# A change to a kernel

A Trainium2 kernel in Tile. Each change is traced through the code before it is run; then its result is given, and at the end why.

## The inputs

From the reference program:

~~~python
D_MODEL = 1024
BATCH = 1
SEQ = 1024
DEPTH = 1
D_S5 = 512
S5_GROUP = 16
S5_GROUPS = D_S5 // S5_GROUP
S5_STATE = 64
D_HY = 512
HY_ORDER = 2
HY_SHORT = 3
HY_BANDS = 16
HY_EMB = 1 + 2 * HY_BANDS
HY_HIDDEN = 64
HY_FAST_DECAY = math.log(1e-2) / 0.3
HY_SLOW_DECAY = math.log(1e-2) / 1.5
N_DIRS = 2
N_BRANCH = 2
D_FF = -(-8 * D_MODEL // (3 * 256)) * 256
D_IN = D_S5 + (HY_ORDER + 1) * D_HY + N_BRANCH * D_MODEL
EPS = 1e-6
kernel_name = "hybrid_s5_hyena_gated_encoder_block"
~~~

The reference program's inputs, by name, type and shape:

~~~text
x: float32 [1, 1024, 1024]
c: float32 [1, 1024]
ada_w: float32 [1, 1024, 6144]
ada_b: float32 [1, 6144]
norm1_g: float32 [1, 1024]
norm2_g: float32 [1, 1024]
w_in: float32 [1, 1024, 4096]
s5_lam_re: float32 [1, 2, 32, 64]
s5_lam_im: float32 [1, 2, 32, 64]
s5_log_step: float32 [1, 2, 32]
s5_b_re: float32 [1, 2, 32, 64, 16]
s5_b_im: float32 [1, 2, 32, 64, 16]
s5_c_re: float32 [1, 2, 32, 16, 64]
s5_c_im: float32 [1, 2, 32, 16, 64]
s5_d: float32 [1, 512]
s5_glu_w: float32 [1, 512, 512]
s5_glu_b: float32 [1, 512]
hy_conv_w: float32 [1, 3, 1536]
hy_conv_b: float32 [1, 1536]
hy_ffn_w1: float32 [1, 33, 64]
hy_ffn_b1: float32 [1, 64]
hy_ffn_w2: float32 [1, 64, 64]
hy_ffn_b2: float32 [1, 64]
hy_ffn_w3: float32 [1, 64, 2048]
hy_ffn_b3: float32 [1, 2048]
hy_freq: float32 [1, 64]
hy_decay: float32 [1, 2048]
hy_bias: float32 [1, 2, 512]
w_branch_a: float32 [1, 512, 1024]
w_branch_b: float32 [1, 512, 1024]
w_out: float32 [1, 1024, 1024]
ffn_w_gu: float32 [1, 1024, 5632]
ffn_w_down: float32 [1, 2816, 1024]
final_g: float32 [1024]
~~~

## The kernel

This version passes the check below. Parts that the changes do not touch are left out, as marked.

~~~python
from contextlib import ExitStack
import numpy as np
import concourse.bass as bass
import concourse.tile as tile
from concourse import mybir
F32 = mybir.dt.float32
F32R = mybir.dt.float32r
I32 = mybir.dt.int32
ACTF = mybir.ActivationFunctionType
ALU = mybir.AluOpType
PSUM = bass.MemoryType.PSUM
DRAM = bass.MemoryType.DRAM
L = 1024
P = 128
MAGIC = 12582912.0
TWO_PI = 6.283185307179586
# ... lines 17 to 33 left out
NCONST = M_OFF + 6 * P
def make_constants():
# ... lines 36 to 59 left out
    s1 = s * np.sin(ph) / 1024
# ... lines 61 to 76 left out
    slot = np.concatenate(ts)
# ... lines 78 to 95 left out
def bc(ap):
    return ap.bitcast(F32)
def split(E, src, hi, lo, lo_eng=None):
    E.nc.scalar.copy(hi, src)
    (lo_eng or E.nc.vector).tensor_tensor(out=lo, in0=src, in1=bc(hi), op=ALU.subtract)
def mm3(E, out, lhs, rhs, start, stop, shared=False):
# ... lines 102 to 105 left out
        E.nc.tensor.matmul(out=out, lhsT=lh, rhs=rh, start=first, stop=False, skip_group_check=shared)
        E.nc.tensor.matmul(out=out, lhsT=lh, rhs=rl, start=False, stop=False, skip_group_check=shared)
        E.nc.tensor.matmul(out=out, lhsT=ll, rhs=rh, start=False, stop=last, skip_group_check=shared)
# ... lines 109 to 140 left out
def emit_filters(E):
    nc, d = E.nc, E.d
    hh, hl, ones = E.hh, E.hl, E.ones_r
    with ExitStack() as ctx:
        fp = ctx.enter_context(E.tc.tile_pool(name="flt", bufs=1, reuse_waits="tile"))
        ps = ctx.enter_context(E.tc.tile_pool(name="flt_ps", bufs=2, space=PSUM, reuse_waits="tile"))
        for o in range(2):
            for hf in range(2):
# ... lines 149 to 175 left out
                ET = fp.tile([P, 8, 256], F32, tag="E", name="ET")
# ... lines 177 to 195 left out
                for ft in (7, 6, 4, 5, 0, 1, 2, 3):
                    pt = ps.tile([P, 2, 256], F32, tag="sp", name="sp")
                    spectrum(E, pt, ft, parts)
                    nk = 3 if ft == 7 else 2
                    kt = fp.tile([P, nk, 256], F32, tag="kt", name="kt", bufs=2)
# ... lines 201 to 211 left out
    V, GP = nc.vector, nc.gpsimd
# ... lines 213 to 223 left out
        V.tensor_tensor(out=ze, in0=T[:, 0:4], in1=T[:, 7:3:-1], op=ALU.add)
        zo = T[:, 0:4]
        V.tensor_tensor(out=zo, in0=zo, in1=T[:, 7:3:-1], op=ALU.subtract)
# ... lines 227 to 229 left out
        V.tensor_tensor(out=q, in0=ze[:, 0:2], in1=ze[:, 3:1:-1], op=ALU.add)
        V.tensor_tensor(out=w[:, 0:2], in0=ze[:, 0:2], in1=ze[:, 3:1:-1], op=ALU.subtract)
# ... lines 232 to 236 left out
        V.tensor_tensor(out=q, in0=zo[:, 0:2], in1=zo[:, 3:1:-1], op=ALU.subtract)
        V.tensor_tensor(out=w[:, 1::-1], in0=zo[:, 0:2], in1=zo[:, 3:1:-1], op=ALU.add)
# ... lines 239 to 253 left out
def dft(E, off, n=P):
    return (E.dft_hi[:, off:off + n], E.dft_lo[:, off:off + n])
def spectrum(E, out, ft, parts):
    for i in range(2):
        hi, lo = (t[:, i] for t in parts["odd" if ft < 4 else "even"])
        if ft < 4:
            lhs = [dft(E, A5_OFF + 512 * kt + P * ft) for kt in range(4)]
            rhs = [(hi[:, kt], lo[:, kt]) for kt in range(4)]
        elif ft < 6:
            lhs = [dft(E, A2_OFF + 256 * kt + P * (ft - 4)) for kt in range(2)]
            rhs = [(hi[:, kt], lo[:, kt]) for kt in range(2)]
        else:
            lhs = [dft(E, M_OFF + P * ((A1, D2), (S4, S2))[i][ft - 6])]
            rhs = [(hi[:, ft - 4], lo[:, ft - 4])]
        mm3(E, out[:, i], lhs, rhs, True, True)
def combine_even(E, pool, EA, EB, EC, ES, G, ce, so):
# ... lines 270 to 273 left out
    TT(out=G[:, :, 0], in0=EA, in1=m4, op=ALU.add)
    TT(out=G[:, :, 1], in0=EA, in1=m4, op=ALU.subtract)
    TT(out=ce[:, 0:2], in0=EC, in1=G[:, 0], op=ALU.add)
    TT(out=ce[:, 3:1:-1], in0=G[:, 0], in1=EC, op=ALU.subtract)
    TT(out=so[:, 0:4:2], in0=ES[:, ::-1], in1=G[:, 1], op=ALU.add)
    TT(out=so[:, 3:0:-2], in0=ES[:, ::-1], in1=G[:, 1], op=ALU.subtract)
def combine_odd(E, YC, YS, ce, so, y):
    TT = E.nc.vector.tensor_tensor
    for i in range(2):
        r = slice(2 * i, 2 * i + 2)
        TT(out=ce[:, r], in0=YS[1 - i][:, ::-1], in1=ce[:, r], op=ALU.add)
        TT(out=so[:, r], in0=YC[i], in1=so[:, r], op=ALU.add)
    TT(out=y[:, 0:4], in0=ce, in1=so, op=ALU.add)
# ... lines 287 to 301 stand in the diff
    nc.gpsimd.tensor_tensor(out=Y[:, 1], in0=t1[:, 1], in1=t2[:, 1], op=ALU.subtract)
    if want_raw:
        return Y, None, None
    yh = pool.tile([P, 2, 256], F32R, tag="yh", name="yh", bufs=2)
    yl = pool.tile([P, 2, 256], F32R, tag="yl", name="yl", bufs=2)
    split(E, Y, yh, yl)
    return Y, yh, yl
def inverse_tiles(pool):
    G = pool.tile([P, 2, 2, 256], F32, tag="G", name="G")
# ... lines 311 to 317 stand in the diff
    for ft, bank, mats in ((7, EA, (D2T, S2T)), (6, EB, (A1, S4))):
        _, yh, yl = product(E, pool, ps, parts, o, hf, ft, False)
        for i in range(2):
            mm3(E, bank[:, i], [dft(E, M_OFF + P * mats[i])], [(yh[:, i], yl[:, i])], i == 0, i == 1, True)
    for kt in range(2):
        _, yh, yl = product(E, pool, ps, parts, o, hf, 4 + kt, False)
        for bank, i in ((EC, 0), (ES, 1)):
# ... lines 325 to 331 stand in the diff
        _, yh, yl = product(E, pool, ps, parts, o, hf, kt, False)
        for banks, i in ((YC, 0), (YS, 1)):
            for t in range(4):
                mm3(E, banks[t // 2][:, t % 2], [dft(E, A5_OFF + 512 * kt + P * t)], [(yh[:, i], yl[:, i])],
                    kt == 0 and t % 2 == 0, kt == 3 and t % 2 == 1, True)
    combine_odd(E, YC, YS, ce, so, y)
def conv_ct(E, pool, ps, T, o, hf, gate):
    nc = E.nc
    parts = fold(E, pool, T, T)
    cs = [slice(0, P), slice(P, 2 * P)]
    inv = lambda n: ps.tile([P, 512], F32, tag="inv", name=n, bufs=4)
    EV = [inv("EV0"), inv("EV1")]
    EO = [inv("EO0"), inv("EO1")]
    for ft, off, mats in ((7, 0, (D2T, S2T)), (6, 256, (A1, S4))):
        Y, _, _ = product(E, pool, ps, parts, o, hf, ft, True)
# ... lines 347 to 350 left out
    for kt in range(2):
        _, yh, yl = product(E, pool, ps, parts, o, hf, 4 + kt, False)
        for c in range(2):
            for i in range(2):
                mm3(E, EO[c][:, 256 * i:256 * i + 256], [(yh[:, i, cs[c]], yl[:, i, cs[c]])],
                    [dft(E, A2_OFF + 256 * kt, 256)], kt == 0 and i == 0, kt == 1 and i == 1, True)
    G, ce, so = inverse_tiles(pool)
    v = lambda ap: ap.rearrange("p (a w) -> p a w", w=P)
    for c in range(2):
        ev, eo = v(EV[c]), v(EO[c])
        combine_even(E, pool, ev[:, 0:2], ev[:, 2:4], eo[:, 0:2], eo[:, 2:4],
                     G[:, :, :, cs[c]], ce[:, :, cs[c]], so[:, :, cs[c]])
    YC, YS = [inv("YC0"), inv("YC1")], [inv("YS0"), inv("YS1")]
    for kt in range(4):
        _, yh, yl = product(E, pool, ps, parts, o, hf, kt, False)
        for c in range(2):
# ... lines 367 to 405 stand in the diff
SIN_C = [-1 / 6, 1 / 120, -1 / 5040, 1 / 362880, -1 / 39916800, 1 / 6227020800]
COS_C = [-1 / 2, 1 / 24, -1 / 720, 1 / 40320, -1 / 3628800, 1 / 479001600]
EXP_C = [1 / 2, 1 / 6, 1 / 24, 1 / 120, 1 / 720, 1 / 5040]
def cmul(E, pool, out, a, b, shape, tag, eng=None, conj=False):
    eng = eng or E.nc.vector
# ... lines 411 to 416 left out
def s5_params(E, op, sp, ps):
    nc, d = E.nc, E.d
    V = nc.vector
    G = 32
    n = [0]
    scr = sp.tile([P, 56, G], F32, name="s5scr")
# ... lines 423 to 425 left out
    def ts(a, s1, s2=None, op0=ALU.mult, op1=None, out=None):
        out = new() if out is None else out
        V.tensor_scalar(out=out, in0=a, scalar1=s1, scalar2=s2, op0=op0, op1=op1 or ALU.bypass)
# ... lines 429 to 431 left out
        V.tensor_tensor(out=out, in0=a, in1=b, op=op)
# ... lines 433 to 435 left out
        V.scalar_tensor_tensor(out=out, in0=a, scalar=s, in1=b, op0=op0, op1=op1)
        return out
    def horner(x, coefs):
        acc = ts(x, coefs[-1], coefs[-2], ALU.mult, ALU.add)
        for c in coefs[-3::-1]:
            tt(acc, x, out=acc)
            ts(acc, c, op0=ALU.add, out=acc)
        return acc
# ... lines 444 to 452 left out
        tt(q, r, ALU.add, out=q)
        ts(k, 127.0, 8388608.0, ALU.add, ALU.mult, out=k)
# ... lines 455 to 463 left out
        pt = ps.tile([P, G], F32, tag="tt", name="ptr")
# ... lines 465 to 474 left out
    tt(step, sc, ALU.add, out=step)
# ... lines 476 to 479 left out
    tt(em1, sc, ALU.add, out=em1)
    th = tt(lim, step)
# ... lines 482 to 489 left out
    stt(s, 1.0, h, ALU.add, ALU.mult, out=s)
# ... lines 491 to 496 left out
    are = tt(mag, m2, ALU.subtract)
# ... lines 498 to 500 left out
    tt(den, t, ALU.add, out=den)
# ... lines 502 to 505 left out
    tt(cre, t, ALU.add, out=cre)
# ... lines 507 to 518 left out
    wl = ts(th, 1.0 / TWO_PI)
# ... lines 520 to 543 left out
    cmul(E, sp, eb, ebt, [x.unsqueeze(1).to_broadcast([P, 8, G]) for x in u8], [P, 8, G], "ebm", conj=True)
    keep = op.tile([P, 5, G], F32, name="s5keep")
# ... lines 546 to 548 left out
def emit_s5(E, before):
    nc, d = E.nc, E.d
    V, GP = nc.vector, nc.gpsimd
    f, b = slice(0, 64), slice(64, 128)
    with ExitStack() as ctx:
        op = ctx.enter_context(E.tc.tile_pool(name="s5k", bufs=1, reuse_waits="tile"))
        ps = ctx.enter_context(E.tc.tile_pool(name="s5_ps", bufs=1, space=PSUM, reuse_waits="tile"))
# ... lines 556 to 560 left out
        with E.tc.tile_pool(name="s5p", bufs=1, reuse_waits="tile") as pp:
            coef, r8, wh, wl, ec, eb = s5_params(E, op, pp, ps)
            before()
        sp = ctx.enter_context(E.tc.tile_pool(name="s5", bufs=1, reuse_waits="tile"))
# ... lines 565 to 578 left out
        T = lambda tag, shape=None, bufs=1: sp.tile(shape or [P, 4, P], F32, tag=tag, name=tag, bufs=bufs)
        for q in range(8):
# ... lines 581 to 637 left out
            D = T("D", bufs=2)
# ... lines 639 to 696 left out
    E.ident = cp.tile([P, P], F32, name="ident")
    nc.sync.dma_start(out=E.ident, in_=d["c_ident"])
    E.ones = cp.tile([P, P], F32, name="ones")
# ... lines 700 to 702 left out
    E.tab = cp.tile([P, 64], F32, name="tab")
    nc.sync.dma_start(out=E.tab, in_=d["c_tab"])
    E.dft_hi, E.dft_lo = (E.dft.tile([P, NCONST], F32R, tag=n, name="dft_" + n) for n in ("hi", "lo"))
    nc.gpsimd.dma_start(out=E.dft_hi, in_=d["c_dft_hi"])
    nc.gpsimd.dma_start(out=E.dft_lo, in_=d["c_dft_lo"])
PK_ADA, PK_N1, PK_N2, PK_GB, PK_CW, PK_CB = 0, 48, 56, 64, 68, 104
PF_C, PF_FB, PF_FR = 0, 8, 10
def load_setup(E, fp):
    nc, d = E.nc, E.d
    first = fp.tile([11, P], F32, name="first")
    rows = E.wp.tile([P, P], F32, tag="wf", name="rows", bufs=2)
    nc.vector.memset(rows, 0.0)
    nc.sync.dma_start(out=first[PF_C:PF_C + 8], in_=d["c"].rearrange("a (r p) -> (a r) p", p=P))
    for off, name in ((PF_FB, "hy_ffn_b1"), (PF_FB + 1, "hy_ffn_b2"), (PF_FR, "hy_freq")):
        nc.sync.dma_start(out=first[off:off + 1].rearrange("a (s c) -> a s c", s=2),
                          in_=d[name].unsqueeze(1).to_broadcast([1, 2, 64]))
    for off, n, name in ((PK_ADA, 48, "ada_b"), (PK_N1, 8, "norm1_g"), (PK_N2, 8, "norm2_g"), (PK_GB, 4, "s5_glu_b"),
                         (PK_CB, 12, "hy_conv_b")):
        nc.gpsimd.dma_start(out=rows[off:off + n], in_=d[name].rearrange("a (r p) -> (a r) p", p=P))
    nc.gpsimd.dma_start(out=rows[PK_CW:PK_CW + 36], in_=d["hy_conv_w"][0].rearrange("k (r p) -> (k r) p", p=P))
# ... lines 723 to 728 left out
    for s in range(2):
        r = slice(64 * s, 64 * s + 64)
        nc.sync.dma_start(out=w2[r, r], in_=d["hy_ffn_w2"][0])
    E.rows, E.mlp_in = (first, rows), (feat, w1, w2)
def emit_setup(E, cp):
    nc = E.nc
    E.pf, E.pk = (cp.tile([P, n], F32, name=f"pk{n}") for n in (11, P))
    for rows, out in zip(E.rows, (E.pf, E.pk)):
        n = rows.shape[0]
        pt = E.mm.tile([P, n], F32, tag="mm", name="pkp")
        nc.tensor.transpose(pt, rows, E.ident[0:n, 0:n])
        nc.vector.tensor_copy(out, pt)
    E.cs = cp.tile([P, 8], F32, name="cs")
    nc.scalar.activation(out=E.cs, in_=E.pf[:, PF_C:PF_C + 8], func=ACTF.Silu)
    E.mod = cp.tile([P, 4, 8], F32, name="mod")
def emit_ada(E, pool):
    nc = E.nc
    for q in (2, 4, 3, 5):
        for hf in range(2):
            acc = pool.tile([P, 512], F32, tag="acc", name="acc")
            for k in range(8):
                w = pool.tile([P, 512], F32, tag="aw", name="aw", bufs=2)
                c0 = L * q + 512 * hf
                nc.sync.dma_start(out=w, in_=E.d["ada_w"][0, P * k:P * k + P, c0:c0 + 512])
                if k == 0:
                    nc.vector.tensor_scalar(out=acc, in0=w, scalar1=col(E.cs, 0), scalar2=None, op0=ALU.mult)
                else:
# ... lines 756 to 774 stand in the diff
    for i in range(8):
        nc.tensor.matmul(out=pt[:, i:i + 1], lhsT=acc[:, P * i:P * i + P], rhs=E.ones[:, 0:1], start=True, stop=True)
    nc.vector.tensor_tensor(out=out, in0=pt, in1=E.pk[:, PK_ADA + 8 * q:PK_ADA + 8 * q + 8], op=ALU.add)
    if gain is not None:
        nc.vector.scalar_tensor_tensor(out=out, in0=out, scalar=1.0, in1=gain, op0=ALU.add, op1=ALU.mult)
def mod_rows(E, q, acc, psum, out):
    nc = E.nc
    nc.sync.dma_start(out=out, in_=E.d["ada_b"][:, L * q:L * q + L].to_broadcast([P, L]))
    pt = psum.tile([P, L], F32, tag="mm", name="modr")
    for i in range(2):
        nc.tensor.matmul(out=pt[:, 512 * i:512 * i + 512], lhsT=E.ones, rhs=acc[:, 512 * i:512 * i + 512],
                         start=True, stop=True)
    nc.vector.tensor_tensor(out=out, in0=pt, in1=out, op=ALU.add)
def sum_sq(E, x, junk, out):
    E.nc.scalar.activation(out=junk, in_=x, func=ACTF.Square, accum_out=out)
def inv_rms(E, ss, n=1):
    nc = E.nc
    V = nc.vector
    v, r, w = (ss[:, i * n:i * n + n] for i in range(3))
    V.tensor_scalar(out=v, in0=v, scalar1=1.0 / L, scalar2=1e-6, op0=ALU.mult, op1=ALU.add)
    nc.scalar.activation(out=r, in_=v, func=ACTF.Sqrt)
    V.reciprocal(r, r)
    V.tensor_tensor(out=w, in0=r, in1=r, op=ALU.mult)
    V.tensor_tensor(out=w, in0=w, in1=v, op=ALU.mult)
    V.tensor_scalar(out=w, in0=w, scalar1=-0.5, scalar2=1.5, op0=ALU.mult, op1=ALU.add)
    V.tensor_tensor(out=r, in0=r, in1=w, op=ALU.mult)
    return r
def normalised_T(E, psum, tag, xs, dg, k):
    pt = psum.tile([P, 4, P], F32, tag=tag, name="xT")
    for i in range(4):
        E.nc.tensor.matmul(out=pt[:, i], lhsT=xs[i][:, P * k:P * k + P], rhs=dg[:, i], start=True, stop=True)
# ... lines 806 to 809 left out
        E.nc.vector.tensor_scalar(out=dg[:, i], in0=E.ident, scalar1=col(r, i), scalar2=None, op0=ALU.mult)
    return dg
def load_w(E, ap, kt=8, cols=P, tile=None):
    nc = E.nc
    f = E.wp.tile([P, kt, cols], F32, tag="wf", name="wf", bufs=2)
    nc.sync.dma_start(out=f, in_=ap.rearrange("(k p) n -> p k n", p=P))
    h, l = (tile(i, [P, kt, cols]) if tile else E.wp.tile([P, kt, cols], F32R, tag=t, name=t, bufs=2)
            for i, t in enumerate(("wh", "wl")))
    split(E, f, h, l, nc.gpsimd)
    return h, l
def dense(E, out, w, act, kt):
    mm3(E, out, [(w[0][:, k], w[1][:, k]) for k in range(kt)], [act(k) for k in range(kt)], True, True)
# ... lines 822 to 826 left out
        E.nc.sync.dma_start(out=w, in_=src)
# ... lines 828 to 830 left out
        E.nc.sync.dma_start(out=w[i], in_=src[:, 4 * i:4 * i + 4])
    return lambda k: w[k // 4][:, k % 4]
def emit_mod1(E, ap, ps, first):
    nc = E.nc
    V = nc.vector
    acc = ap.tile([P, L], F32, name="shacc")
# ... lines 837 to 850 left out
    pt = ps.tile([P, 16], F32, tag="mcol", name="mcol")
# ... lines 852 to 855 left out
    V.tensor_tensor(out=E.mod[:, 0:2].rearrange("p a b -> p (a b)"), in0=pt, in1=E.pk[:, PK_ADA:PK_ADA + 16], op=ALU.add)
    V.scalar_tensor_tensor(out=E.mod[:, 1], in0=E.mod[:, 1], scalar=1.0, in1=E.pk[:, PK_N1:PK_N1 + 8],
                           op0=ALU.add, op1=ALU.mult)
def emit_stats1(E):
    ss = E.cp.tile([P, 24], F32, name="ss1")
    E.x8 = []
    room = [E.dft.tile([P, NCONST], F32, tag=n, name="x3") for n in ("hi", "lo")]
# ... lines 863 to 866 left out
            x = E.wp.tile([P, L], F32, tag="wh", name="x", bufs=2)
        E.nc.sync.dma_start(out=x, in_=E.d["x"][0, P * t:P * t + P])
        sum_sq(E, x, E.cv.tile([P, L], F32, tag="cv", name="junk", bufs=3), col(ss, t))
        E.x8.append(x)
    E.r1 = inv_rms(E, ss, 8)
def emit_norm1(E):
    nc = E.nc
    xn = {}
    for th in range(2):
        xs = E.x8[4 * th:4 * th + 4]
        dg = diagonals(E, E.wp, "wl", E.r1[:, 4 * th:4 * th + 4])
        for k in range(8):
            xn[k, th] = E.h1.tile([P, 2, 512], F32, tag=f"k{k}", name="xn")[:, 1] if th else \
                E.h0.tile([P, 512], F32, tag=f"l{k}", name="xn")
            nc.scalar.copy(xn[k, th], normalised_T(E, E.mm, "mm", xs, dg, k))
    for th in range(2):
        for k in range(8):
# ... lines 884 to 886 left out
            if th:
                hl = E.h1.tile([P, 2, 512], F32R, tag=f"k{k}", name=f"hT{k}")
# ... lines 889 to 893 left out
            split(E, h, hi, lo)
            if th == 1:
                nc.sync.dma_start(out=E.hspill[k, 0], in_=bc(hi))
                nc.sync.dma_start(out=E.hspill[k, 1], in_=bc(lo))
def proj(E, c):
    w = load_w(E, E.d["w_in"][0, :, P * c:P * c + P])
    pt = E.mm.tile([P, L], F32, tag="mm", name="pj")
    for th in range(2):
        dense(E, pt[:, 512 * th:512 * th + 512], w, lambda k: E.hT[k, th], 8)
    return pt
def emit_conv(E, ct):
    nc = E.nc
    V = nc.vector
    pt = proj(E, 4 + ct)
    w = [col(E.pk, PK_CW + 12 * k + ct) for k in range(3)]
# ... lines 909 to 911 left out
    nc.scalar.activation(out=a, in_=pt, func=ACTF.Identity, scale=w[1], bias=col(E.pk, PK_CB + ct))
    pt = u
    M, A = ALU.mult, ALU.add
    V.scalar_tensor_tensor(out=a[:, 1:L], in0=pt[:, 0:L - 1], scalar=w[0], in1=a[:, 1:L], op0=M, op1=A)
    if ct >= 8:
        V.scalar_tensor_tensor(out=a[:, 0:L - 1], in0=pt[:, 1:L], scalar=w[2], in1=a[:, 0:L - 1], op0=M, op1=A)
        nc.sync.dma_start(out=E.x2[ct - 8], in_=a)
# ... lines 919 to 921 left out
    V.scalar_tensor_tensor(out=s[:, :, 0], in0=u4[:, :, 1:P + 1], scalar=w[2], in1=a4[:, :, 0:P], op0=M, op1=A)
    V.scalar_tensor_tensor(out=s[:, :, 1, P - 1:0:-1], in0=u4[:, :, P + 1:256], scalar=w[2], in1=a4[:, :, P:255],
                           op0=M, op1=A)
    V.scalar_tensor_tensor(out=s[:, 0:3, 1, 0], in0=u4[:, 1:4, 0], scalar=w[2], in1=a4[:, 0:3, 255], op0=M, op1=A)
    V.tensor_copy(s[:, 3, 1, 0:1], a[:, L - 1:L])
    dst = (E.vT if ct < 4 else E.x1T)[(ct % 4) // 2]
    o = P * (ct % 2)
    for g in range(2):
        tp = E.mm.tile([P, 4, P], F32, tag="mm", name="tp")
# ... lines 931 to 933 left out
        nc.scalar.copy(tt, tp)
        nc.sync.dma_start(out=dst[:, 4 * g:4 * g + 4, o:o + P], in_=tt)
def emit_u(E, ct):
    pt = proj(E, ct)
    u = E.cv.tile([P, 8, P], F32, tag="cv", name="us", bufs=3)
# ... lines 939 to 946 stand in the diff
        E.nc.sync.dma_start(out=E.gates[c], in_=g)
def emit_gates_b(E, psum):
    nc = E.nc
    for th in range(2):
        if th == 1:
            for k in range(8):
                hi = E.h0.tile([P, 512], F32R, tag=f"h{k}", name=f"hT{k}")
                lo = E.h0.tile([P, 512], F32R, tag=f"l{k}", name=f"lT{k}")
# ... lines 955 to 961 stand in the diff
            g = E.gp.tile([P, 512], F32, tag="g", name="g", bufs=2)
            nc.scalar.activation(out=g, in_=pt, func=ACTF.Tanh, scale=0.5)
            nc.sync.dma_start(out=E.gates[c, :, 512 * th:512 * th + 512], in_=g)
def emit_glu(E):
    nc, d = E.nc, E.d
    V = nc.vector
    hb = E.cp.tile([P, 4], F32, name="hb")
    V.tensor_scalar(out=hb, in0=E.pk[:, PK_GB:PK_GB + 4], scalar1=0.5, scalar2=None, op0=ALU.mult)
    nat = lambda ap: ap.rearrange("p (j t) -> p t j", t=8)
    with E.tc.tile_pool(name="glu", bufs=1, reuse_waits="tile") as zp:
        zf = []
        zh, zl = ([zp.tile([P, L], F32R, name=f"z{n}{i}") for i in range(4)] for n in "hl")
        for i in range(4):
            f = zp.tile([P, 8, P], F32, name=f"zf{i}")
# ... lines 976 to 979 left out
            V.tensor_tensor(out=nat(zl[i]), in0=f, in1=nat(bc(zh[i])), op=ALU.subtract)
            zf.append(f)
        for c in range(4):
            w = load_w(E, d["s5_glu_w"][0, :, P * c:P * c + P], 4)
            pt = E.mm.tile([P, L], F32, tag="mm", name="gl")
            for th in range(2):
                r = slice(512 * th, 512 * th + 512)
                dense(E, pt[:, r], w, lambda k: (zh[k][:, r], zl[k][:, r]), 4)
            sg = E.cv.tile([P, L], F32, tag="cv", name="sg", bufs=3)
            nc.scalar.activation(out=sg, in_=pt, func=ACTF.Tanh, bias=col(hb, c), scale=0.5)
            V.scalar_tensor_tensor(out=sg, in0=sg, scalar=1.0, in1=zf[c].rearrange("p t j -> p j t"),
                                   op0=ALU.add, op1=ALU.mult)
            hl = zp.tile([P, 2, L], F32R, tag="za", name="za", bufs=2)
# ... lines 993 to 1042 stand in the diff
                    split(E, f, wh[:, k:k + 4], wl[:, k:k + 4])
                for i in range(4):
                    pt = psum.tile([P, 256], F32, tag="mm", name="wop")
                    r = slice(P * i, P * i + P)
                    mm3(E, pt, [(E.mT[k, th][0][:, r], E.mT[k, th][1][:, r]) for k in range(8)],
                        [(wh[:, k], wl[:, k]) for k in range(8)], True, True)
                    tmp = op.tile([P, 256], F32, tag="tmp", name="tmp", bufs=3)
                    x = x1[4 * th + i][:, cs]
                    V.tensor_tensor(out=tmp, in0=pt, in1=E.g1[:, cs], op=ALU.mult)
                    V.tensor_tensor(out=x, in0=x, in1=tmp, op=ALU.add)
            xs = x1[4 * th:4 * th + 4]
            ss = op.tile([P, 12], F32, tag="ss", name="ss2", bufs=2)
            for i in range(4):
                sum_sq(E, xs[i], op.tile([P, L], F32, tag="junk", name="junk2"), col(ss, i))
            dg = diagonals(E, op, "dg", inv_rms(E, ss, 4))
            for k in range(8):
                pt = normalised_T(E, psum, "mm", xs, dg, k)
                h = op.tile([P, 512], F32, tag="hk", name="hk2", bufs=2)
                nc.scalar.activation(out=h, in_=pt, func=ACTF.Identity, scale=col(E.mod[:, 3], k), bias=col(E.mod[:, 2], k))
                hl = [E.actT.tile([P, 512], F32R, tag="a", name="h2T") for _ in range(2)]
                split(E, h, hl[0], hl[1])
                E.hT[k, th] = hl
FF = 22
def emit_ffn(E, psum, ps2, x1):
    nc, d = E.nc, E.d
    V = nc.vector
    blocks = [(0, 6), (6, 12), (12, 18), (18, 22)]
    with E.tc.tile_pool(name="ffn", bufs=1, reuse_waits="tile") as fp:
        act_tile = lambda k, shape: fp.tile(shape, F32R, tag=f"act{k}", name="act", bufs=6)
        def scaled_add(t, cs, acc):
            tmp = fp.tile([P, 512], F32, tag="tmp", name="tmp", bufs=2)[:, 0:cs.stop - cs.start]
            V.tensor_tensor(out=tmp, in0=acc, in1=E.g2[:, cs], op=ALU.mult)
            V.tensor_tensor(out=x1[t][:, cs], in0=x1[t][:, cs], in1=tmp, op=ALU.add)
        for f0, f1 in blocks:
            act = []
            for f in range(f0, f1):
                pts = []
                for part in range(2):
                    c0 = part * FF * P + f * P
                    w = load_w(E, d["ffn_w_gu"][0, :, c0:c0 + P])
                    pt = psum.tile([P, L], F32, tag="mm", name="gu")
                    for th in range(2):
                        dense(E, pt[:, 512 * th:512 * th + 512], w, lambda k: E.hT[k, th], 8)
                    pts.append(pt)
# ... lines 1087 to 1091 left out
                act.append(a)
            n = f1 - f0
            down = lambda g, m, cs: d["ffn_w_down"][0, (f0 + g) * P:(f0 + g + m) * P, cs]
            if f1 < FF:
                for q in range(4):
                    cs = slice(256 * q, 256 * q + 256)
                    w = []
                    for g in range(0, n, 4):
                        m = min(4, n - g)
                        hl = load_w(E, down(g, m, cs), m, 256)
                        w += [(hl[0][:, i], hl[1][:, i]) for i in range(m)]
                    banks = [ps2.tile([P, 2, 256], F32, tag="dn", name="dn", bufs=4) for _ in range(4)]
                    for i in range(n):
                        for t in range(8):
                            r = slice(P * t, P * t + P)
# ... lines 1107 to 1111 left out
            for half in range(2):
                cs = slice(512 * half, 512 * half + 512)
                w = []
                for g in range(0, n, 2):
                    hl = load_w(E, down(g, 2, cs), 2, 512, act_tile if half else None)
                    w += [(hl[0][:, i], hl[1][:, i]) for i in range(2)]
                for t in range(8):
                    r = slice(P * t, P * t + P)
# ... lines 1120 to 1126 left out
                    sum_sq(E, x1[t], y, col(ss, 0))
                    V.scalar_tensor_tensor(out=y, in0=x1[t], scalar=inv_rms(E, ss), in1=E.fg, op0=ALU.mult, op1=ALU.mult)
                    nc.sync.dma_start(out=d["out"][0, P * t:P * t + P], in_=y)
def hybrid_block(tc, d):
    E = Env()
    E.tc, E.nc, E.d = tc, tc.nc, d
    nc = E.nc
    pool = lambda st, name, **kw: st.enter_context(tc.tile_pool(name=name, bufs=kw.pop("bufs", 1), reuse_waits="tile", **kw))
    with ExitStack() as top:
        dp = top.enter_context(tc.tile_pool(name="dram", bufs=1, space=DRAM))
# ... lines 1137 to 1152 stand in the diff
                E.mm = pool(s2, "mmB", bufs=2, space=PSUM)
                E.h1 = pool(s2, "h1")
                s3 = ExitStack()
                hhp = pool(s3, "hhp", side="right")
                E.hh, E.hl = (hhp.tile([P, L], F32R, name=n) for n in ("hh", "hl"))
                E.ones_r = hhp.tile([P, P], F32R, name="ones_r")
                with ExitStack() as s4:
                    ada1 = pool(s4, "ada1", side="right")
                    mlp = pool(s4, "mlp", side="right")
                    ps = pool(s4, "st_ps", space=PSUM)
# ... lines 1163 to 1167 left out
                    emit_mlp(E, mlp, ps)
                    emit_mod1(E, ada1, ps, first)
# ... lines 1170 to 1173 left out
                s3.close()
# ... lines 1175 to 1177 left out
                for ct in range(4, 12):
                    emit_conv(E, ct)
                emit_gates_a(E)
                emit_glu(E)
                adap = pool(s1, "ada", side="right")
# ... lines 1183 to 1203 stand in the diff
        "s5_b_im", "s5_c_re", "s5_c_im", "s5_d", "s5_glu_w", "s5_glu_b", "hy_conv_w", "hy_conv_b", "hy_ffn_w1",
        "hy_ffn_b1", "hy_ffn_w2", "hy_ffn_b2", "hy_ffn_w3", "hy_ffn_b3", "hy_freq", "hy_decay", "hy_bias",
        "w_branch_a", "w_branch_b", "w_out", "ffn_w_gu", "ffn_w_down", "final_g"]
_OUTS = [((1, 1024, 1024), "float32")]
def kernel(**inputs):
# ... lines 1209 to 1227 left out
~~~

## The check

Each version is built for the chip and then run in the instruction-level simulator with its race detector on. The run must end, and the outputs must be finite and agree with the reference within bounds. A version can fail by a data race, a semaphore race, a deadlock, NaN or inf, wrong values, a read of memory that it has not written, or a refusal by the build. The simulator fills memory that was never written with NaN and refuses most reads of bytes that still belong to an earlier tile. Tile gives a tile its slot at its first write; tiles of one tag take their slots in the order in which the code first writes them, while other ready work may be reordered; a deadlock over slots is found when the kernel is built. The race detector takes semaphore waits and drains, with what follows from them, as order. Queue order serves between TensorE's matmuls and transposes, except in the row-tile case below; on another engine it does not order a compute instruction's write after an earlier compute instruction's read, whatever the distance. It also counts as data races, when nothing orders them, two engines on one PSUM bank and 32-partition quadrant, reads included; two matmuls from different row tiles of one tiling mode into one bank and quadrant; and two Pool instructions in which different Q7 cores both read or both write the same 16 partitions, the cores being counted from each operand's start partition. A wait on an engine's compute instruction covers its earlier compute instructions. Most reads of SBUF or PSUM bytes last written under another tensor's name are refused, padding included.

## Change 1, to the kernel above

~~~diff
--- before.py
+++ after.py
@@ -287,15 +287,20 @@
     TT(out=y[:, 7:3:-1], in0=ce, in1=so, op=ALU.subtract)
 def product(E, pool, ps, parts, o, hf, ft, want_raw):
     nc = E.nc
-    nk = 3 if ft == 7 else 2
-    kt = pool.tile([P, 3, 256], F32, tag="kt", name="kt", bufs=2)
-    nc.sync.dma_start(out=kt[:, 0:nk], in_=E.kspec[o, hf, ft, :, 0:nk])
+    kt = pool.tile([P, 2, 256], F32, tag="kt", name="kt", bufs=2)
+    nc.sync.dma_start(out=kt, in_=E.kspec[o, hf, ft, :, 0:2])
+    if ft == 7:
+        k2 = pool.tile([P, 256], F32, tag="k2", name="k2")
+        nc.sync.dma_start(out=k2, in_=E.kspec[o, hf, ft, :, 2])
     pt = ps.tile([P, 2, 256], F32, tag="sp", name="sp", bufs=2)
     spectrum(E, pt, ft, parts)
-    t1 = pool.tile([P, 2, 256], F32, tag="t1", name="t1")
-    t2 = pool.tile([P, 2, 256], F32, tag="t2", name="t2")
-    kr = kt[:, 0:3:2] if ft == 7 else kt[:, 0:1].to_broadcast([P, 2, 256])
-    nc.vector.tensor_tensor(out=t1, in0=pt, in1=kr, op=ALU.mult)
+    t1 = pool.tile([P, 2, 256], F32, tag="t1", name="t1", bufs=2)
+    t2 = pool.tile([P, 2, 256], F32, tag="t2", name="t2", bufs=2)
+    if ft == 7:
+        nc.vector.tensor_tensor(out=t1[:, 0], in0=pt[:, 0], in1=kt[:, 0], op=ALU.mult)
+        nc.vector.tensor_tensor(out=t1[:, 1], in0=pt[:, 1], in1=k2, op=ALU.mult)
+    else:
+        nc.vector.tensor_tensor(out=t1, in0=pt, in1=kt[:, 0:1].to_broadcast([P, 2, 256]), op=ALU.mult)
     nc.vector.tensor_tensor(out=t2, in0=pt[:, ::-1], in1=kt[:, 1:2].to_broadcast([P, 2, 256]), op=ALU.mult)
     Y = pool.tile([P, 2, 256], F32, tag="Y", name="Y", bufs=2)
     nc.gpsimd.tensor_tensor(out=Y[:, 0], in0=t1[:, 0], in1=t2[:, 0], op=ALU.add)
@@ -311,7 +316,7 @@
     ce = pool.tile([P, 4, 256], F32, tag="ce", name="ce")
     so = pool.tile([P, 4, 256], F32, tag="so", name="so")
     return G, ce, so
-def conv_tc(E, pool, ps, T, o, hf, y):
+def conv_tc(E, pool, ps, T, o, hf, y, inverse):
     parts = fold(E, pool, T, T)
     inv = lambda n: ps.tile([P, 2, 256], F32, tag="inv", name=n, bufs=4)
     EA, EB, EC, ES = inv("EA"), inv("EB"), inv("EC"), inv("ES")
@@ -325,7 +330,7 @@
             for t in range(2):
                 mm3(E, bank[:, t], [dft(E, A2_OFF + 256 * kt + P * t)], [(yh[:, i], yl[:, i])],
                     kt == 0 and t == 0, kt == 1 and t == 1, True)
-    G, ce, so = inverse_tiles(pool)
+    G, ce, so = inverse
     combine_even(E, pool, EA, EB, EC, ES, G, ce, so)
     YC, YS = [inv("YC0"), inv("YC1")], [inv("YS0"), inv("YS1")]
     for kt in range(4):
@@ -367,39 +372,60 @@
             for bank, i in ((YC, 0), (YS, 1)):
                 mm3(E, bank[c], [(yh[:, i, cs[c]], yl[:, i, cs[c]])], [dft(E, A5_OFF + 512 * kt, 512)],
                     kt == 0, kt == 3)
+    yy = pool.tile([P, 2, 8, P], F32, tag="T", name="yy", bufs=3)
     for c in range(2):
-        yc, ysn = v(YC[c]), v(YS[c])
-        y = pool.tile([P, 8, P], F32, tag="yy", name="yy")
+        yc, ysn, y = v(YC[c]), v(YS[c]), yy[:, c]
         combine_odd(E, [yc[:, 0:2], yc[:, 2:4]], [ysn[:, 0:2], ysn[:, 2:4]], ce[:, :, cs[c]], so[:, :, cs[c]], y)
         gate(c, y)
-def emit_hyena(E):
+def emit_hyena(E, fill):
     nc = E.nc
     with ExitStack() as ctx:
         hp = ctx.enter_context(E.tc.tile_pool(name="hy", bufs=1, reuse_waits="tile"))
         ps = ctx.enter_context(E.tc.tile_pool(name="hy_ps", bufs=1, space=PSUM, reuse_waits="tile"))
         E.m32 = hp.tile([P, 5 * P], F32, name="m32")
         nc.vector.tensor_tensor(out=E.m32, in0=bc(E.dft_hi[:, M_OFF + P:]), in1=bc(E.dft_lo[:, M_OFF + P:]), op=ALU.add)
-        T2 = []
+        inverse = [inverse_tiles(hp)]
+        T1, T2 = [], []
         for hf in range(2):
-            T = hp.tile([P, 8, 256], F32, tag="T", name="T", bufs=3)
-            nc.sync.dma_start(out=T, in_=E.vT[hf])
+            T1.append(hp.tile([P, 8, 256], F32, tag="T", name="T", bufs=3))
+            nc.sync.dma_start(out=T1[hf], in_=E.vT[hf])
+        for hf in range(2):
+            if hf:
+                inverse.append(inverse_tiles(hp))
             y = hp.tile([P, 8, 256], F32, tag="T", name="y", bufs=3)
-            conv_tc(E, hp, ps, T, 0, hf, y)
-            for i in range(4):
-                r = slice(2 * i, 2 * i + 2)
-                x1 = hp.tile([P, 2, 256], F32, tag="x1", name="x1")
-                nc.sync.dma_start(out=x1, in_=E.x1T[hf, :, r])
-                nc.vector.tensor_tensor(out=y[:, r], in0=y[:, r], in1=x1, op=ALU.mult)
+            x1 = hp.tile([P, 8, 256], F32, tag="x", name="x1")
+            nc.sync.dma_start(out=x1, in_=E.x1T[hf])
+            conv_tc(E, hp, ps, T1[hf], 0, hf, y, inverse[hf])
+            for i in range(2):
+                r = slice(4 * i, 4 * i + 4)
+                nc.vector.tensor_tensor(out=y[:, r], in0=y[:, r], in1=x1[:, r], op=ALU.mult)
             T2.append(y)
-        for hf in range(2):
+        def gated(hf, tag, bufs):
+            xx = hp.tile([P, 2, L], F32, tag=tag, name="x2", bufs=bufs)
+            nc.sync.dma_start(out=xx, in_=E.x2[2 * hf:2 * hf + 2].rearrange("c p t -> p c t"))
             def gate(c, y):
-                x2 = hp.tile([P, 4, 2, P], F32, tag="x2", name="x2")
-                nc.sync.dma_start(out=x2.rearrange("p a b j -> p (a b j)"), in_=E.x2[2 * hf + c])
+                x2 = xx[:, c].rearrange("p (a b j) -> p a b j", a=4, b=2)
                 yv = y.rearrange("p (a b) j -> p a b j", b=2)
                 nc.vector.tensor_tensor(out=x2[:, :, 0], in0=yv[:, :, 0], in1=x2[:, :, 0], op=ALU.mult)
                 nc.vector.tensor_tensor(out=x2[:, :, 1], in0=yv[:, :, 1, ::-1], in1=x2[:, :, 1], op=ALU.mult)
-                nc.sync.dma_start(out=E.zb[2 * hf + c], in_=x2.rearrange("p a b j -> p (a b j)"))
+                if hf == 1:
+                    keep(hf, c)
+            def keep(hf, c):
+                i = 2 * hf + c
+                for th in range(2):
+                    for k in range(2):
+                        E.z[i, k, th] = h0_tile(E, i, k, th)
+                    split(E, xx[:, c, 512 * th:512 * th + 512], E.z[i, 0, th], E.z[i, 1, th])
             conv_ct(E, hp, ps, T2[hf], 1, hf, gate)
+            return keep
+        E.z = {}
+        keep = gated(0, "x", 1)
+        at = E.tc.cur_priority
+        fill()
+        for c in range(2):
+            keep(0, c)
+        with E.tc.high_priority(E.tc.cur_priority - at):
+            gated(1, "T", 3)
 LOG2E = 1.4426950408889634
 LN2_HI = 0.693359375
 LN2_LO = -2.12194440e-4
@@ -756,19 +782,17 @@
                     nc.vector.scalar_tensor_tensor(out=acc, in0=w, scalar=col(E.cs, k), in1=acc,
                                                    op0=ALU.mult, op1=ALU.add)
             nc.sync.dma_start(out=E.acc[q - 2, :, 512 * hf:512 * hf + 512], in_=acc)
-def emit_ada_end(E, psum, pool):
-    nc = E.nc
-    with ExitStack() as st:
-        ap = pool(st, "ada")
-        for q in (2, 4, 3, 5):
-            acc = ap.tile([P, L], F32, tag="acc", name="acc", bufs=2)
-            nc.sync.dma_start(out=acc, in_=E.acc[q - 2])
-            if q in (2, 5):
-                mod_rows(E, q, acc, psum, E.g1 if q == 2 else E.g2)
-            else:
-                mod_columns(E, q, acc, psum, E.mod[:, q - 1], E.pk[:, PK_N2:PK_N2 + 8] if q == 4 else None)
-            if q == 2:
-                nc.vector.tensor_scalar(out=E.g1, in0=E.g1, scalar1=0.5, scalar2=None, op0=ALU.mult)
+def emit_ada_end(E, psum, room):
+    nc = E.nc
+    for q in (2, 4, 3, 5):
+        acc = room(q - 2)
+        nc.sync.dma_start(out=acc, in_=E.acc[q - 2])
+        if q in (2, 5):
+            mod_rows(E, q, acc, psum, E.g1 if q == 2 else E.g2)
+        else:
+            mod_columns(E, q, acc, psum, E.mod[:, q - 1], E.pk[:, PK_N2:PK_N2 + 8] if q == 4 else None)
+        if q == 2:
+            nc.vector.tensor_scalar(out=E.g1, in0=E.g1, scalar1=0.5, scalar2=None, op0=ALU.mult)
 def mod_columns(E, q, acc, psum, out, gain=None):
     nc = E.nc
     pt = psum.tile([P, 8], F32, tag="mm", name="modp")
@@ -939,8 +963,9 @@
     E.nc.scalar.copy(u, pt.rearrange("p (j t) -> p t j", t=8))
     for g in range(8):
         E.nc.sync.dma_start(out=E.uS[8 * ct + g].rearrange("t c j -> c t j"), in_=u[16 * g:16 * g + 16])
+GATES_A = 12
 def emit_gates_a(E):
-    for c in range(8):
+    for c in range(GATES_A):
         pt = proj(E, 16 + c)
         g = E.cv.tile([P, L], F32, tag="cv", name="ga", bufs=3)
         E.nc.scalar.activation(out=g, in_=pt, func=ACTF.Tanh, scale=0.5)
@@ -955,7 +980,7 @@
                 nc.sync.dma_start(out=bc(hi), in_=E.hspill[k, 0])
                 nc.sync.dma_start(out=bc(lo), in_=E.hspill[k, 1])
                 E.hT[k, 1] = (hi, lo)
-        for c in range(8, 16):
+        for c in range(GATES_A, 16):
             w = load_w(E, E.d["w_in"][0, :, 2048 + P * c:2048 + P * c + P])
             pt = psum.tile([P, 512], F32, tag="mm", name="gp")
             dense(E, pt, w, lambda k: E.hT[k, th], 8)
@@ -993,50 +1018,59 @@
             nc.scalar.mul(hl[:, 0], sg, 0.5)
             V.scalar_tensor_tensor(out=hl[:, 1], in0=sg, scalar=0.5, in1=bc(hl[:, 0]), op0=ALU.mult, op1=ALU.subtract)
             nc.sync.dma_start(out=E.za[c], in_=bc(hl))
-def emit_merge(E, psum, za):
+def h0_tile(E, n, part, th):
+    t = f"{'hl'[part]}{2 * n + th}"
+    return E.h0.tile([P, 512], F32R, tag=t, name="z" + t)
+def branch(E, out, w, z, th):
+    dense(E, out, w, lambda k: (z[k, 0, th], z[k, 1, th]), 4)
+def emit_branch_a(E, psum):
+    nc, d = E.nc, E.d
+    z = {}
+    for i in range(4):
+        for k in range(2):
+            for th in range(2):
+                z[i, k, th] = h0_tile(E, i, k, th)
+                nc.sync.dma_start(out=bc(z[i, k, th]), in_=E.za[i, :, k, 512 * th:512 * th + 512])
+    for c in range(8):
+        w = load_w(E, d["w_branch_a"][0, :, P * c:P * c + P], 4)
+        for th in range(2):
+            r = slice(512 * th, 512 * th + 512)
+            g = E.gp.tile([P, 512], F32, tag="g", name="ga", bufs=2)
+            nc.sync.dma_start(out=g, in_=E.gates[c, :, r])
+            pt = psum.tile([P, 512], F32, tag="mm", name="br")
+            branch(E, pt, w, z, th)
+            nc.vector.scalar_tensor_tensor(out=g, in0=g, scalar=1.0, in1=pt, op0=ALU.add, op1=ALU.mult)
+            nc.sync.dma_start(out=E.ya[c, :, r], in_=g)
+def emit_merge(E, psum, between):
     nc, d = E.nc, E.d
     V = nc.vector
     for th in range(2):
         for c in range(8):
             E.mT[c, th] = [E.actT.tile([P, 512], F32R, tag="a", name="mT") for _ in range(2)]
     with E.tc.tile_pool(name="brb", bufs=1, reuse_waits="tile") as zp:
-        za = [[za(i, k) for i in range(4)] for k in range(2)]
-        for i in range(4):
-            for k in range(2):
-                nc.sync.dma_start(out=bc(za[k][i]), in_=E.za[i, :, k])
-        zb = [[zp.tile([P, L], F32R, name=f"zb{i}{k}") for i in range(4)] for k in range(2)]
-        def branch(c, name, z, gate, tag, bufs):
-            g = zp.tile([P, L], F32, tag=tag, name=tag, bufs=bufs)
-            nc.sync.dma_start(out=g, in_=E.gates[gate])
-            w = load_w(E, d[name][0, :, P * c:P * c + P], 4)
-            pt = psum.tile([P, L], F32, tag="mm", name="br")
+        for c in range(8):
+            w = load_w(E, d["w_branch_b"][0, :, P * c:P * c + P], 4)
             for th in range(2):
                 r = slice(512 * th, 512 * th + 512)
-                dense(E, pt[:, r], w, lambda k: (z[0][k][:, r], z[1][k][:, r]), 4)
-            V.scalar_tensor_tensor(out=g, in0=g, scalar=1.0, in1=pt, op0=ALU.add, op1=ALU.mult)
-            return g
-        ahead = 3
-        ya = {c: branch(c, "w_branch_a", za, c, "ga", ahead) for c in range(ahead)}
-        for i in range(4):
-            f = zp.tile([P, L], F32, tag="zbf", name="zbf", bufs=2)
-            nc.sync.dma_start(out=f, in_=E.zb[i])
-            split(E, f, zb[0][i], zb[1][i])
-        for c in range(8):
-            g = branch(c, "w_branch_b", zb, 8 + c, "gb", 2)
-            V.tensor_tensor(out=g, in0=g, in1=ya[c], op=ALU.add)
-            for th in range(2):
-                split(E, g[:, 512 * th:512 * th + 512], *E.mT[c, th])
-            if c + ahead < 8:
-                ya[c + ahead] = branch(c + ahead, "w_branch_a", za, c + ahead, "ga", ahead)
-def emit_out(E, psum, x1):
+                g = zp.tile([P, 512], F32, tag="gb", name="gb", bufs=3)
+                nc.sync.dma_start(out=g, in_=E.gates[8 + c, :, r])
+                y = zp.tile([P, 512], F32, tag="ya", name="ya", bufs=3)
+                nc.sync.dma_start(out=y, in_=E.ya[c, :, r])
+                pt = psum.tile([P, 512], F32, tag="mm", name="br")
+                branch(E, pt, w, E.z, th)
+                V.scalar_tensor_tensor(out=g, in0=g, scalar=1.0, in1=pt, op0=ALU.add, op1=ALU.mult)
+                V.tensor_tensor(out=g, in0=g, in1=y, op=ALU.add)
+                split(E, g, *E.mT[c, th])
+            if c == 3:
+                between()
+def emit_out(E, psum, x1, even):
     nc, d = E.nc, E.d
     V = nc.vector
     with E.tc.tile_pool(name="wo", bufs=1, reuse_waits="tile") as op:
         for th in range(2):
             for q in range(4):
                 cs = slice(256 * q, 256 * q + 256)
-                wh = op.tile([P, 8, 256], F32R, tag="woh", name="woh", bufs=2)
-                wl = op.tile([P, 8, 256], F32R, tag="wol", name="wol", bufs=2)
+                wh, wl = ((op if q % 2 else even).tile([P, 8, 256], F32R, tag=t, name=t) for t in ("woh", "wol"))
                 for k in range(0, 8, 4):
                     f = E.wp.tile([P, 4, 256], F32, tag="wf", name="wof", bufs=2)
                     nc.sync.dma_start(out=f, in_=d["w_out"][0, P * k:P * k + 4 * P, cs].rearrange("(k p) n -> p k n", p=P))
@@ -1137,16 +1171,18 @@
         D = lambda name, shape: dp.tile(shape, F32, name=name)
         E.kspec = D("kspec", [2, 2, 8, P, 3, 256])
         E.vT, E.x1T = D("vT", [2, P, 8, 256]), D("x1T", [2, P, 8, 256])
-        E.x2, E.zb, E.za = D("x2", [4, P, L]), D("zb", [4, P, L]), D("za", [4, P, 2, L])
+        E.x2, E.za = D("x2", [4, P, L]), D("za", [4, P, 2, L])
         E.klines, E.uS = D("klines", [32, 16, 240]), D("uS", [32, 8, 16, P])
         E.zS = [D(f"zS{i}", [8, 8, 16, P]) for i in range(4)]
         E.acc = D("acc", [4, P, L])
+        E.ya = D("ya", [8, P, L])
         E.gates, E.hspill = D("gates", [16, P, L]), D("hspill", [8, 2, P, 512])
         E.cp = pool(top, "const")
         E.wp = pool(top, "w")
         E.hT, E.mT = {}, {}
-        with ExitStack() as s1:
-            E.h0 = pool(s1, "h0")
+        wo, s1 = ExitStack(), ExitStack()
+        with ExitStack() as s0:
+            E.h0 = pool(s0, "h0")
             E.dft = pool(s1, "dft")
             with ExitStack() as s2:
                 E.cv = pool(s2, "cv")
@@ -1183,21 +1219,23 @@
             with ExitStack() as s2:
                 E.gp = pool(s2, "gp")
                 mm = pool(s2, "mmC", bufs=2, space=PSUM)
-                emit_hyena(E)
-                emit_gates_b(E, mm)
+                emit_hyena(E, lambda: [emit_gates_b(E, mm), emit_branch_a(E, mm)])
                 emit_ada(E, adap)
-        mm = pool(top, "mmD", bufs=2, space=PSUM)
-        xp = pool(top, "x1")
-        E.actT = pool(top, "actT", bufs=38, side="right")
-        rows = pool(top, "rows")
-        E.g1, E.g2, E.fg = (rows.tile([P, L], F32, name=n) for n in ("g1", "g2", "fg"))
-        emit_merge(E, mm, lambda i, k: xp.tile([P, L], F32R, tag=f"x{i}{k}", name="za"))
-        x1 = [xp.tile([P, L], F32, tag=f"x{t // 2}{t % 2}", name="x1") for t in range(8)]
-        emit_ada_end(E, mm, pool)
-        nc.sync.dma_start(out=E.fg, in_=d["final_g"].rearrange("(a c) -> a c", a=1).to_broadcast([P, L]))
-        for t in range(8):
-            nc.sync.dma_start(out=x1[t], in_=d["x"][0, P * t:P * t + P])
-        emit_out(E, mm, x1)
+            s1.close()
+            mm = pool(top, "mmD", bufs=2, space=PSUM)
+            E.actT = pool(top, "actT", bufs=38, side="right")
+            xp = pool(top, "x1", side="right")
+            rows = pool(top, "rows", side="right")
+            E.g1, E.g2, E.fg = (rows.tile([P, L], F32, name=n) for n in ("g1", "g2", "fg"))
+            woA = pool(wo, "woA", side="right")
+            nc.sync.dma_start(out=E.fg, in_=d["final_g"].rearrange("(a c) -> a c", a=1).to_broadcast([P, L]))
+            room = lambda t: xp.tile([P, L], F32, tag=f"x{t}", name="x1")
+            emit_merge(E, mm, lambda: emit_ada_end(E, mm, lambda i: room(4 + i)))
+            x1 = [room(t) for t in range(8)]
+            for t in range(8):
+                nc.sync.dma_start(out=x1[t], in_=d["x"][0, P * t:P * t + P])
+        emit_out(E, mm, x1, woA)
+        wo.close()
         ps2 = pool(top, "dn", space=PSUM)
         emit_ffn(E, mm, ps2, x1)
 _INS = ["x", "c", "ada_w", "ada_b", "norm1_g", "norm2_g", "w_in", "s5_lam_re", "s5_lam_im", "s5_log_step", "s5_b_re",
~~~

### Trace

1. The hunks, in order.
- `product`: `kt` shrinks to [P,2,256], new `k2` [P,256], `t1`/`t2` get two slots, and the `ft == 7` multiply splits in two.
- `conv_tc`: takes `inverse` as an argument.
- `conv_ct`: the `yy` tile moves to tag "T" with three slots.
- `emit_hyena`: both `T1` loads come first. Tag "x" holds `x1` and the first `xx`. Results stay in SBUF as `E.z` under h0 tags, `fill` is called between the halves, and the second half gets raised priority.
- `emit_ada_end`: accumulators come from `room`.
- Gates: `GATES_A = 12`.
- Merge: branch a becomes its own phase writing DRAM `E.ya`; branch b uses `E.z`.
- `emit_out`: even q uses `woA`.
- `hybrid_block`: `s0` holds h0, `s1.close()` is explicit, and `x1`, `rows` and `woA` move to the right side.

2. Does `k2` hold the right row, and was it written? The old `kt[:, 0:3:2]` paired `pt[:, 0]` with row 0 and `pt[:, 1]` with row 2. Now row 0 comes from `kt[:, 0]`, and row 2 from `E.kspec[o, hf, ft, :, 2]`. `emit_filters` has `nk = 3 if ft == 7 else 2` for its source tile; its store lies among omitted lines, but the old code read the same row 2. The shapes [P,256] match. Each VectorE multiply takes one PSUM input and one SBUF input, within the one-PSUM-input limit in the Trainium skill's PSUM page. `t2` reads `kt[:, 1:2]`, which is still inside a two-row tile.

3. Do the "T" slots cycle? First writes in code order: `T1[0]` in s0, `T1[1]` in s1, y(0) in s2, then y(1) at `combine_odd` of the second `conv_tc`. `T1[0]` was last needed by the first `conv_tc`, so y(1) takes s0. The first `yy` needs a slot after y(1): `T1[1]` is finished once the second `conv_tc` ends, so it takes s1. Then come the second `xx` and the second `yy`. y(0) is released by the first `conv_ct`, and the first `yy` by `gate`, so s2 and s1 come free for them. Every wait points to earlier work, and no cycle appears. Each is 8192 bytes: 8·256·4, 2·1024·4 and 2·8·128·4.

4. Tag "x" has one slot. x1(0) ends with its two multiplies. x1(1) is written next, since its DMA follows in code. The first `xx` follows x1(1), and is held until `keep(0, c)` after `fill()`. The second half asks for tag "T", not "x". So the held tile blocks nothing.

5. Inverse tiles. `G`, `ce` and `so` have one slot each, and `inverse.append` creates the second set before its use. Slots are given at first write in `combine_even`, so early creation reserves nothing. `conv_ct` still calls `inverse_tiles(pool)`. The order is conv_tc 0, conv_tc 1, conv_ct 0, conv_ct 1, matching code order.

6. Gating. The load takes `E.x2[2 * hf:2 * hf + 2]` as p, c, t. `xx[:, c]` viewed as (a b j) = 4·2·128 equals the old layout. `gate` writes both b halves before `keep` splits columns 0:512 and 512:1024. All 1024 columns are written by the DMA and then gated.

7. Can h0 slots deadlock under raised priority? Take tag h4. It holds `hT[4,0]`, then the th=1 reload in `emit_gates_b`, then za for i=2, th=0 (2·2+0), then E.z[2,0,0]. Code order is exactly this, with `gated(1)` traced after `fill()`. The priority raise may advance conv_ct arithmetic, but the split into h4 must wait for the branch-a readers. Does anything in `fill` need what `gated(1)` holds? `fill` uses `E.gp`, `E.wp`, mmC and h0; `gated(1)` holds hy and hy_ps slots. These are disjoint apart from h0, where the order is one-way. Tags h0..h3 go to `keep(0, c)` after `fill` and have no link with h4..h7. The cycle does not close.

8. PSUM in this phase: hy_ps has sp two banks and inv four, and mmC has two slots of [P,512], one bank each. That is eight. No bank is shared by live tiles.

9. Space in the hyena phase. Removed or changed old: kt 6144 + t1/t2 4096 + x1 2048 + x2 4096 + yy 4096 = 20480. New: kt 4096 + k2 1024 + t1/t2 8192 + x 8192 = 21504. Growth is 1024 bytes. The temporaries of `fold` are omitted, so the total cannot be formed.

10. Gates: `proj(E, 16 + c)` reaches 16+11 = 27, below 32 column blocks. `emit_gates_b` covers 12..15 and both th, so all sixteen are written. Branch a reads 0..7, while branch b reads `E.gates[8 + c]`, 8..15.

11. Branch a. The za reads `E.za[i, :, k, 512*th...]` fill all sixteen tiles before matmuls. `E.ya[c, :, r]` is written for c 0..7 and both halves before merge reads it. DRAM tiles come from the pool `dp`, so the dependency is tracked. `emit_merge` then adds `y` to the gated branch b, the same sum as before.

12. Merge: E.z has i 0..3, from keep(0) i=0,1 and keep(1) i=2,3, and `branch` reads k 0..3. `E.mT[c, th]` are first written c-major, once each: 32 of 38 actT slots.

13. `between()` at c == 3: order q 2,4,3,5 uses room 4+0, 4+2, 4+1, 4+3, so tags x4, x6, x5, x7. Each [P,L] is loaded from `E.acc[q - 2]`. Then x1[4..7] reuse them after the column or row matmuls. The mmD slots grow to two banks for `modr`, giving four banks. `E.g1` and E.mod are complete before `emit_out` reads them.

14. Space in the merge phase, without cp and wp, in KiB. Old: x1 32 + actT 76 + rows 12 + brb (zb 32, ga 12, gb 8, zbf 8) = 180. New: h0 32 + actT 76 + x1 32 + rows 12 + woA 16 + brb 12 = 180. The total is equal, so the merge phase cannot newly overflow.
In `emit_out`, h0 and brb are gone and wo takes about 31.

15. Pool nesting. On the right: `ada` closes at `s1.close()`, then actT, x1, rows and woA are pushed, and `wo.close()` pops woA on top. On the left: h0 stands under dft, and `s0` ends after brb has closed, with E.z no longer read. PSUM: mmC closes with s2, before mmD. `woA` keeps one slot per tag; even q reuse waits for the earlier even q's matmuls, alternating with `op`.

16. Weighing. No race, stale read or slot cycle follows from the printed lines. The riskiest access is the E.z write into h4..h7 from the raised-priority half, against za readers. It is closed by code order of the tag, `fill()` standing before `gated(1, "T", 3)`. What is left is the extra KiB in the hyena phase and the behaviour of `high_priority`. The forecast is a pass.

Verdict before the run: it passes the check (chance of passing: 77 in 100).

### Result

The version passed the check.

## Why change 1 passed

A near version deadlocked:

~~~text
DeadlockException: Deadlock detected!
Tile x1_8388 (needed by I-8816, InstDMACopy from kernel.py::1232) is waiting for a slot of tag 'x1' (without tag= or offset=, a tile's tag is its name) of pool 'x1' (bufs=1); all of that tag's slots are held by x1_8387.
Tile tmp_8984 (needed by I-8985, InstTensorTensor from kernel.py::1081) is waiting for a slot of tag 'tmp' (without tag= or offset=, a tile's tag is its name) of pool 'wo' (bufs=3); all of that tag's slots are held by tmp_8890, tmp_8918, tmp_8946.
Tile wof_9426 (needed by I-9427, InstDMACopy from kernel.py::1072) is waiting for a slot of tag 'wf' of pool 'w' (bufs=2); all of that tag's slots are held by wof_9195, wof_9199.
[cut]
~~~

From that version to this one (the hunks that bear on the fault; 10 others are left out):

~~~diff
--- before.py
+++ after.py
@@ -1225,8 +1229,8 @@
             E.g1, E.g2, E.fg = (rows.tile([P, L], F32, name=n) for n in ("g1", "g2", "fg"))
             woA = pool(wo, "woA", side="right")
-            emit_ada_end(E, mm, pool)
             nc.sync.dma_start(out=E.fg, in_=d["final_g"].rearrange("(a c) -> a c", a=1).to_broadcast([P, L]))
-            x1 = [xp.tile([P, L], F32, name="x1") for t in range(8)]
-            emit_merge(E, mm)
+            room = lambda t: xp.tile([P, L], F32, tag=f"x{t}", name="x1")
+            emit_merge(E, mm, lambda: emit_ada_end(E, mm, lambda i: room(4 + i)))
+            x1 = [room(t) for t in range(8)]
             for t in range(8):
                 nc.sync.dma_start(out=x1[t], in_=d["x"][0, P * t:P * t + P])
~~~

The near version broke at the residual tiles. It made them with `xp.tile([P, L], F32, name="x1") for t in range(8)` in a pool with one slot. The message states the deciding rule: a tile without `tag=` or `offset=` takes its name as tag. All eight therefore shared one slot, yet all must live together. `emit_out` adds into `x1[4 * th + i]`, `normalised_T` for one half needs four of them, and `emit_ffn` reads every `x1[t]` to the end.

The DMA into `x1_8388` waits for `x1_8387`. That tile's last reader, in `emit_ffn`, depends on `E.hT`, which is built from the other tiles, so the slot is never freed. The stuck `tmp` and `wof` tiles are likely consequences, since their consumers depend on rows that never load.

This version writes `room = lambda t: xp.tile([P, L], F32, tag=f"x{t}", name="x1")`. Eight tags give eight slots, so the shared name no longer matters. The ada accumulators borrow `room(4 + i)` for i = 0, 2, 1, 3, that is x4, x6, x5, x7. They are written earlier in code than `x1[4]` to `x1[7]`, and their last readers are the matmuls of `mod_rows` and `mod_columns`, so those slots come free. The kernel before change 1 was protected by `tag=f"x{t // 2}{t % 2}"`.

The trace in hindsight. Step 13 decided it in part: it follows tags x4 to x7 and their reuse by the residual tiles. It does not ask whether all eight `x1` tiles have separate slots, which is what failed in the near version, and step 16 ranks the h4 to h7 reuse as riskiest instead. Steps 3 and 5 assume nothing awkward in the left-out parts of `fold` and `combine_even`, step 2 rests on an unseen `kspec` store, and step 9 could not total the hyena phase. The pass settles the extra 1024 bytes there and the slot order under `high_priority` for this build; the simulator run says nothing about the chip.

To carry over. When a change makes several tiles in a loop or lambda from a pool with one slot per tag, check that each tile which must live at the same time has its own tag, or that their shared tag has enough `bufs`; by the message, a shared name without `tag=` or `offset=` is a shared tag, and with `bufs=1` a shared slot.
